# A change to a kernel

A Trainium2 kernel in Tile for eight cores. Each change is traced through the code before it is run; then its result is given, and at the end why.

## The inputs

From the reference program:

~~~python
D_MODEL = 1024
BATCH = 1
SEQ = 1024
DEPTH = 2
N_A_LAYERS = DEPTH // 2
N_B_LAYERS = DEPTH - N_A_LAYERS
CHUNK = 128
GMLP_WIDTH = 2 * D_MODEL
GMLP_GROUPS = 8
N_HEADS = 16
HEAD_DIM = D_MODEL // N_HEADS
D_FF = 4 * D_MODEL
Q_BLOCK = 128
MOD_INIT = 0.5
EPS = 1e-6
kernel_name = "yoco_gmlp_stickbreaking_hybrid"
_drawn_inputs = setup_float32
def setup_float32(seed: int = 0) -> dict:
    key = jax.random.key(0)
    ks = jax.random.split(key, 20)
    D = D_MODEL
    W = GMLP_WIDTH
    def nrm(k, shape, s):
        return jax.random.normal(k, shape, jnp.float32) * s
    return {
        "x": nrm(ks[0], (BATCH, SEQ, D), 1.0),
        "c": nrm(ks[1], (BATCH, D), 1.0),
        "mod_w": nrm(ks[2], (DEPTH, D, 6 * D), MOD_INIT * D ** -0.5),
        "mod_b": nrm(ks[3], (DEPTH, 6 * D), 0.02),
        "norm_g": 1.0 + nrm(ks[4], (DEPTH, 2, D), 0.02),
        "mlp_w_up": nrm(ks[5], (DEPTH, D, D_FF), D ** -0.5),
        "mlp_w_down": nrm(ks[6], (DEPTH, D_FF, D), D_FF ** -0.5),
        "a_w_in": nrm(ks[7], (N_A_LAYERS, D, 2 * W), D ** -0.5),
        "a_v_norm_g": 1.0 + nrm(ks[8], (N_A_LAYERS, W), 0.02),
        "a_w_spatial": nrm(ks[9], (N_A_LAYERS, GMLP_GROUPS, CHUNK, CHUNK), CHUNK ** -0.5),
        "a_b_spatial": 1.0 + nrm(ks[10], (N_A_LAYERS, GMLP_GROUPS, CHUNK), 0.02),
        "a_w_out": nrm(ks[11], (N_A_LAYERS, W, D), W ** -0.5),
        "kv_mod_w": nrm(ks[12], (D, 2 * D), MOD_INIT * D ** -0.5),
        "kv_mod_b": nrm(ks[13], (2 * D,), 0.02),
        "kv_norm_g": 1.0 + nrm(ks[14], (D,), 0.02),
        "kv_w": nrm(ks[15], (D, 2 * D), D ** -0.5),
        "k_norm_g": 1.0 + nrm(ks[16], (HEAD_DIM,), 0.02),
        "b_w_q": nrm(ks[17], (N_B_LAYERS, D, D), D ** -0.5),
        "q_norm_g": 1.0 + nrm(ks[18], (N_B_LAYERS, HEAD_DIM), 0.02),
        "b_w_out": nrm(ks[19], (N_B_LAYERS, D, D), D ** -0.5),
    }
def setup_float32(seed=0):
    import zlib
    import numpy as np
    out = dict(_drawn_inputs(seed))
    spreads = {}
    factors = {'norm_g': 2.775,
     'a_v_norm_g': 8.0,
     'a_b_spatial': 7.583,
     'kv_mod_b': 6.496,
     'kv_norm_g': 8.0,
     'k_norm_g': 8.0,
     'q_norm_g': 8.0}
    for name, (base, spread) in spreads.items():
        noise = np.random.default_rng([zlib.crc32(name.encode()), seed]).standard_normal(out[name].shape)
        drawn = base * np.exp(spread * noise) if base else spread * noise
        out[name] = __import__('jax').numpy.asarray(drawn.astype(out[name].dtype))
    for name, factor in factors.items():
        out[name] = (out[name] * factor).astype(out[name].dtype)
    return out
def setup_inputs():
    return {k: jnp.asarray(v).astype(jnp.bfloat16) for k, v in setup_float32(0).items()}
~~~

## The kernel

This version passes the check below. Parts that the changes do not touch are left out, as marked.

~~~python
from contextlib import ExitStack
import concourse.bass as bass
from concourse import mybir
from concourse.masks import make_identity
ACT = mybir.ActivationFunctionType
ALU = mybir.AluOpType
ENG = mybir.EngineType
BF = mybir.dt.bfloat16
F16 = mybir.dt.float16
F32 = mybir.dt.float32
G = [list(range(8))]
EPS = 1e-6
NEG = -1e30
ALL8 = ("core_a", "core_b", "hbm")
def input_shard_spec():
    return {
        "mlp_w_up": (None, None, ALL8),
        "mlp_w_down": (None, ALL8, None),
        "a_w_spatial": (None, ALL8, None, None),
        "a_b_spatial": (None, ALL8, None),
        "a_v_norm_g": (None, ALL8),
        "a_w_out": (None, ALL8, None),
        "b_w_q": (None, None, ALL8),
        "b_w_out": (None, ALL8, None),
    }
def kernel(tc, ins, outs):
    nc = tc.nc
    out = outs[0]
    pid = nc.sync.partition_id()
    with ExitStack() as es:
        const = es.enter_context(tc.sbuf_pool(name="const", bufs=1))
        wp = es.enter_context(tc.sbuf_pool(name="wp", bufs=1))
        act = es.enter_context(tc.sbuf_pool(name="act", bufs=2))
        mwp_stack = ExitStack()
        mwp = mwp_stack.enter_context(tc.sbuf_pool(name="mwp", bufs=1))
        pp = es.enter_context(tc.psum_pool(name="pp", bufs=4))
        pa = es.enter_context(tc.psum_pool(name="pa", bufs=2))
        def dep(inst, on, sync):
            kind = mybir.DependencyClass.Sync if sync else mybir.DependencyClass.NoSync
            tc.add_manual_dep(inst.ins, on.ins.name,
                              mybir.DependencyInfo(kind, mybir.DependencyReason.DATA), reason="order")
        def rows128(ap):
            return ap.rearrange("(k p) -> k p", p=128)
        def kp(ap):
            return ap.rearrange("(k p) c -> p k c", p=128)
        mw, modb = {}, {}
        def load_mod(i, src, bsrc, n, off, gate=None, pool=mwp, tag=None):
            mw[i] = pool.tile([128, 8, 128 * n], BF, name=f"mw{i}", tag=tag or f"mw{i}")
            modb[i] = const.tile([8, 128], BF, name=f"modb{i}")
            d = nc.sync.dma_start(out=mw[i][:], in_=kp(src)[:, :, bass.ds(pid * (128 * n) + off, 128 * n)])
# ... lines 51 to 87 stand in the diff
        w_out = wp.tile([128, 2, 1024], BF, name="w_out")
        def load_up(l, gate):
            if l == 1:
                up[l] = wp.tile([128, 8, 512], BF, name=f"up{l}")
            dep(nc.sync.dma_start(out=up[l][:], in_=kp(ins["mlp_w_up"][l, :, :])), gate, True)
        def load_dn(l, gate):
            if l == 1:
# ... lines 95 to 108 stand in the diff
        make_identity(nc, ident[:])
        ident16 = const.tile([128, 128], F16, name="ident16")
        onesD = const.tile([128, 128], BF, name="onesD")
        nc.vector.memset(onesD[:], 1.0 / 1024)
        bones = const.tile([128, 128], BF, name="bones")
        nc.vector.memset(bones[:], 0.0)
        for e in range(2):
            nc.vector.memset(bones[64 * e:64 * e + 64, 64 * e:64 * e + 64], 1.0 / 64)
        def mask(name, dt, op, fill, base, cm):
            t = const.tile([128, 128], dt, name=name)
            nc.gpsimd.memset(t[:], 0.0 if fill else 1.0)
            nc.gpsimd.affine_select(out=t[:], in_=t[:], compare_op=op, fill=fill, base=base,
                                    pattern=[[-cm, 128]], channel_multiplier=cm)
            return t
        tri = mask("tri", BF, ALU.is_ge, 0.0, 0, 1)
        tric = mask("tric", BF, ALU.is_gt, 0.0, 0, -1)
        negm = mask("negm", BF, ALU.is_gt, NEG, 0, -1)
        keep = mask("keep", F16, ALU.is_gt, 0.0, 0, -1)
        nc.gpsimd.tensor_copy(ident16[:], ident[:])
        epsb = const.tile([128, 1], F32, name="epsb")
        nc.vector.memset(epsb[:], EPS)
        def ps_mm(dtype=F32, shape=(128, 512)):
            return pp.tile(list(shape), dtype, name="mm")
        def exchange(dst, src, stream, **word):
            reducing = "reduce" in word
            with tc.collective(replica_groups=G, shared_outs=[dst], shared_ins=[src] if reducing else [],
                               sems=1, stream=stream) as cc:
                inc = cc.remote_dma_broadcast_einops(dst, src, remote_sem=cc.sems[0], **word)
                cc.wait_inc(cc.sems[0], inc, acquire=[dst], acquire_for_writing=[src] if reducing else [])
            return cc.last_trigger
        def allgather(dst, src, stream):
            return exchange(dst, src, stream, repeat="R p f -> S p R f")
        def rscatter(dst, src, stream):
            return exchange(dst, src, stream, reduce="R p (S a) f -> S p (a f)", op=ALU.add, sizes={"S": 8})
        def alltoall(dst, src, stream):
            return exchange(dst, src, stream, rearrange="R p S f -> S p R f")
        def rsqrt(dst, src, scale, w):
            x = act.tile([128, 64], F32, name="rx")[:, 0:w]
            nc.vector.tensor_scalar(x, src, scale, EPS, ALU.mult, ALU.add)
            i = act.tile([128, 64], mybir.dt.int32, name="ri")[:, 0:w]
            nc.vector.tensor_scalar(i, x.bitcast(mybir.dt.int32), 1, None, ALU.arith_shift_right)
            nc.vector.tensor_scalar(i, i, -1.0, 1597463007.0, ALU.mult, ALU.add)
            y = i.bitcast(F32)
            t = act.tile([128, 64], F32, name="rt")[:, 0:w]
            for it in range(3):
                nc.vector.tensor_tensor(t, y, y, ALU.mult)
# ... lines 155 to 173 stand in the diff
            return a[:]
        xT = []
        pending = {0: [], 1: []}
        def absorb(h):
            for kind, t, k0, nk in pending[h]:
                x = xT[h][:, k0:k0 + nk, :].rearrange("p k f -> p (k f)")
                if kind == "fold":
                    nc.vector.tensor_tensor(x, x, t, ALU.add)
                else:
                    ps = ps_mm()
                    for r in range(8):
# ... lines 185 to 205 stand in the diff
                nc.vector.tensor_tensor(own[:], xa[:], s.unsqueeze(2).to_broadcast([128, 8, 64]), ALU.add)
            every = act.tile([128, 8, 512], BF, name="nall")
            trig = allgather(every[:], own[:].rearrange("p k f -> p (k f)"), "AB"[h])
            return every, trig
        cnt = [0]
        def evict_scaled(dst, ps, g, dve_every=2):
            cnt[0] += 1
            if cnt[0] % dve_every:
                nc.scalar.activation(dst, ps, ACT.Copy, scale=g)
            else:
                nc.vector.tensor_scalar(dst, ps, g, None, ALU.mult)
        def rf(t):
            return t.rearrange("p (r f) -> p r f", r=8)
        def project(h, lhs, rhss, gate, pieces=1, a2a=False, hooks={}):
            n, nk = len(rhss), 8 // pieces
            trig = None
            parts = act.tile([128, pieces, 8, 64 * nk], BF, name="part")
            if a2a:
                recvs = act.tile([128, pieces, 8, 64 * nk], BF, name="recv", tag="hT", bufs=1)
            for k in range(8):
                if k % nk == 0:
                    part = parts[:, k // nk, :, :]
                ps = ps_mm()
# ... lines 229 to 231 left out
                evict_scaled(part[:, :, 64 * kk:64 * kk + 64], rf(ps[:]), gate[:, k:k + 1])
                if kk == nk - 1:
                    if a2a:
                        red = recvs[:, k // nk, :, :]
                        trig = alltoall(red, part, "AB"[h])
                    else:
                        red = act.tile([128, 64 * nk], BF, name=f"red{nk}")
                        red = red[:]
                        trig = rscatter(red, part, "AB"[h])
                    pending[h].append(("a2a" if a2a else "fold", red, k - kk, nk))
                if k in hooks:
                    hooks[k]()
            return trig
        def mlp(h, l, every, gate, hooks={}, **kw):
            hid = act.tile([128, 4, 512], BF, name="hid")
            for i in range(4):
                ps = ps_mm()
# ... lines 249 to 277 stand in the diff
                ps = ps_mm()
# ... lines 279 to 285 stand in the diff
                    sq = mwp.tile([128, 256], BF, name="vsq", bufs=2)
                    if n % 2:
                        nc.scalar.activation(sq[:], vg[:, n, :], ACT.Square, accum_out=vss[:, n:n + 1])
                    else:
                        nc.vector.scalar_tensor_tensor(sq[:], vg[:, n, :], 1.0, vg[:, n, :], ALU.mult, ALU.mult,
# ... lines 291 to 314 stand in the diff
                    nc.tensor.matmul(ps[:, 128 * n:128 * n + 128], g["vg"][:, n, 128 * i:128 * i + 128],
                                     wsn[:, n, :], start=True, stop=True)
                z = mwp.tile([128, 4, 128], F32, name="zg", bufs=2)
                nc.vector.scalar_tensor_tensor(z[:], ps[:].rearrange("p (n t) -> p n t", n=4),
                                               vecs2[:, 8 + i:9 + i],
                                               bsp[:].unsqueeze(1).to_broadcast([128, 4, 128]),
                                               ALU.mult, ALU.add)
                nc.vector.tensor_tensor(g["uz"][:, i, :], z[:].rearrange("p n t -> p (n t)"), g["u"][:, i, :], ALU.mult)
        def gmlp_out(h, **kw):
            uz = gs[h]["uz"]
            return project(h, lambda i, k: w_out[:, i, 128 * k:128 * k + 128], [uz[:, i, :] for i in range(2)],
                           g1_0, **kw)
        qT = const.tile([128, 1024], BF, name="qT")
        kT = const.tile([128, 1024], BF, name="kT")
        vT = const.tile([128, 1032], F32, name="vT")
# ... lines 330 to 372 stand in the diff
            sps = [mwp.tile([128, 8, 512], BF, name=f"sp{e}", tag=("mw1", "sp1")[e]) for e in range(2)]
            for e, j in order:
                c0 = max(0, (j - 4 * h) * 128)
                diag = j >= 4 * h
                z = pa.tile([128, 512], F32, name="az", bufs=3)
                nc.tensor.matmul(z[:, c0:512], kT[64 * e:64 * e + 64, 128 * j:128 * j + 128],
                                 qT[64 * e:64 * e + 64, 512 * h + c0:512 * h + 512],
                                 start=True, stop=not diag)
                if diag:
# ... lines 382 to 389 stand in the diff
            def av(e, j):
                c0, wt = wts.pop((e, j))
                nc.tensor.matmul(po[64 * e:64 * e + 64, c0:512], dv[:, j, 64 * e:64 * e + 64], wt[:, c0:512],
                                 start=(j == nj - 1), stop=(j == 0), skip_group_check=True)
            for n, (e, j) in enumerate(order):
                c0 = max(0, (j - 4 * h) * 128)
                diag = j >= 4 * h
                if j < nj - 1:
                    cp = max(0, (j + 1 - 4 * h) * 128)
                    nc.tensor.matmul(acc[e][:, cp:512], tric[:], sp[e, j + 1][:, cp:512], start=False, stop=False,
                                     skip_group_check=True)
                nc.tensor.matmul(acc[e][:, c0:512], tri[:], sp[e, j][:, c0:512], start=(j == nj - 1), stop=(j == 0),
                                 skip_group_check=True)
                if n >= 2:
                    av(*order[n - 2])
                wt = act.tile([128, 512], F16, name="wt", bufs=4)
                nc.scalar.activation(wt[:, c0:512], acc[e][:, c0:512], ACT.Exp, scale=-1.0)
                if diag:
                    nc.vector.tensor_tensor(wt[:, c0:c0 + 128], wt[:, c0:c0 + 128], keep[:], ALU.mult)
# ... lines 409 to 412 left out
            nc.vector.tensor_tensor(oT[:], po[:], vT[:, 512 * h + 7:512 * h + 519], ALU.add)
            return project(h, lambda i, k: wo[:, k, :], [oT[:]], g1_1)
        def final(h):
            for q in range(2):
                mine = [p for p in pending[h] if p[3] == 4 and p[2] == 4 * q]
                if mine:
                    rest = [p for p in pending[h] if p not in mine]
                    pending[h] = mine
                    absorb(h)
                    pending[h] = rest
                else:
                    absorb(h)
                xb = act.tile([128, 4, 64], BF, name="xb")
                nc.vector.tensor_copy(xb[:], xT[h][:, 4 * q:4 * q + 4, :])
                rows = act.tile([64, 512], BF, name="rows")
                ps = ps_mm(BF, (64, 512))
                for k in range(4):
                    nc.tensor.transpose(ps[:, 128 * k:128 * k + 128], xb[:, k, :], ident[:])
                nc.vector.tensor_copy(rows[:], ps[:])
                fin = act.tile([64, 8, 512], BF, name="fin", tag="nall")
                allgather(fin[:], rows[:], "AB"[h])
# ... lines 434 to 545 stand in the diff
~~~

## The check

Each version is built for the chip and then run in the instruction-level simulator with its race detector on. The run must end, and the outputs must be finite and agree with the reference within bounds. A version can fail by a data race, a semaphore race, a deadlock, NaN or inf, wrong values, a read of memory that it has not written, or a refusal by the build. The simulator fills memory that was never written with NaN and refuses most reads of bytes that still belong to an earlier tile. Tile gives a tile its slot at its first write; tiles of one tag take their slots in the order in which the code first writes them, while other ready work may be reordered; a deadlock over slots is found when the kernel is built. The race detector takes semaphore waits and drains, with what follows from them, as order. Queue order serves between TensorE's matmuls and transposes, except in the row-tile case below; on another engine it does not order a compute instruction's write after an earlier compute instruction's read, whatever the distance. It also counts as data races, when nothing orders them, two engines on one PSUM bank and 32-partition quadrant, reads included; two matmuls from different row tiles of one tiling mode into one bank and quadrant; and two Pool instructions in which different Q7 cores both read or both write the same 16 partitions, the cores being counted from each operand's start partition. A wait on an engine's compute instruction covers its earlier compute instructions. Most reads of SBUF or PSUM bytes last written under another tensor's name are refused, padding included.

## Change 1, to the kernel above

~~~diff
--- before.py
+++ after.py
@@ -51,37 +51,24 @@
             if gate is not None:
                 dep(d, gate, True)
             nc.sync.dma_start(out=modb[i][0:n, :], in_=rows128(bsrc[bass.ds(pid * (128 * n) + off, 128 * n)]))
-        vec = const.tile([64, 128], BF, name="vec")
-        nc.vector.memset(vec[:], 0.0)
+        cvec = const.tile([8, 128], BF, name="cvec")
+        vec = const.tile([32, 128], BF, name="vec")
+        vec2 = const.tile([32, 128], BF, name="vec2")
         xrow = act.tile([128, 4, 1024], BF, name="xrow", tag="hk", bufs=1)
-        nc.scalar.dma_start(out=vec[0:8, :], in_=rows128(ins["c"][0, :]))
-        load_mod(0, ins["mod_w"][0, :, :], ins["mod_b"][0, :], 2, 0)
-        for n in range(2):
-            nc.scalar.dma_start(out=xrow[:, 2 * n:2 * n + 2, :],
-                                in_=ins["x"][0, 256 * n:256 * n + 256, :].rearrange("(n p) d -> p n d", p=128))
-        nc.scalar.dma_start(out=vec[8:40, :], in_=rows128(ins["norm_g"][:, :, :].flatten()))
         xr = const.tile([128, 1024], BF, name="xr")
-        for h in (1, 0):
-            nc.sync.dma_start(out=xr[64 * h:64 * h + 64, :],
-                              in_=ins["x"][0, bass.ds(pid * 64 + 512 * h, 64), :])
         w_in = wp.tile([128, 8, 512], BF, name="w_in")
         w_in_d = kp(ins["a_w_in"][0, :, :])
-        for s in (1, 0):
-            nc.sync.dma_start(out=w_in[:, :, 256 * s:256 * s + 256],
-                              in_=w_in_d[:, :, bass.ds(pid * 256 + 2048 * s, 256)])
         ws = const.tile([128, 128], BF, name="ws")
-        nc.sync.dma_start(out=ws[:], in_=ins["a_w_spatial"][0, 0, :, :])
         bsp = const.tile([128, 128], BF, name="bsp")
-        nc.sync.dma_start(out=bsp[:], in_=ins["a_b_spatial"][0, 0, :].partition_broadcast(128))
-        vec2 = const.tile([64, 128], BF, name="vec2")
+        def load_x(eng, n):
+            eng.dma_start(out=xrow[:, 2 * n:2 * n + 2, :],
+                          in_=ins["x"][0, 256 * n:256 * n + 256, :].rearrange("(n p) d -> p n d", p=128))
+        nc.scalar.dma_start(out=cvec[:], in_=rows128(ins["c"][0, :]))
+        load_x(nc.scalar, 0)
+        nc.scalar.dma_start(out=vec[:], in_=rows128(ins["norm_g"][:, :, :].flatten()))
         nc.vector.memset(vec2[:], 0.0)
-        nc.sync.dma_start(out=vec2[0:8, :], in_=rows128(ins["kv_norm_g"][:]))
-        nc.sync.dma_start(out=vec2[8:10, :], in_=rows128(ins["a_v_norm_g"][0, :]))
-        for e in range(2):
-            nc.sync.dma_start(out=vec2[10:11, 64 * e:64 * e + 64], in_=ins["k_norm_g"][:].unsqueeze(0))
-            nc.sync.dma_start(out=vec2[11:12, 64 * e:64 * e + 64], in_=ins["q_norm_g"][:, :])
         up, dn = {}, {}
-        wq = wkv = wo = None
+        wqkv = wo = None
         for l in range(1):
             up[l] = wp.tile([128, 8, 512], BF, name=f"up{l}")
             dn[l] = wp.tile([128, 4, 1024], BF, name=f"dn{l}")
@@ -95,14 +82,13 @@
                 dn[l] = wp.tile([128, 4, 1024], BF, name=f"dn{l}")
             dep(nc.sync.dma_start(out=dn[l][:], in_=kp(ins["mlp_w_down"][l, :, :])), gate, True)
         def load_qkv(gate):
-            nonlocal wq, wkv, wo
+            nonlocal wqkv, wo
             w = wp.tile([128, 8, 512], BF, name="wqkvo", tag="w_in")
-            wq, wkv = w[:, :, 384:512], w[:, :, 0:256]
-            wo = w[:, :, 256:384]
-            dep(nc.sync.dma_start(out=wq, in_=kp(ins["b_w_q"][0, :, :])), gate, True)
+            wqkv, wo = w[:, :, 0:384], w[:, :, 384:512]
+            dep(nc.sync.dma_start(out=w[:, :, 256:384], in_=kp(ins["b_w_q"][0, :, :])), gate, True)
             kvd = kp(ins["kv_w"][:, :])
             for s in range(2):
-                nc.sync.dma_start(out=wkv[:, :, 128 * s:128 * s + 128],
+                nc.sync.dma_start(out=w[:, :, 128 * s:128 * s + 128],
                                   in_=kvd[:, :, bass.ds(pid * 128 + 1024 * s, 128)])
             nc.sync.dma_start(out=wo, in_=ins["b_w_out"][0, :, :].rearrange("p (k c) -> p k c", k=8))
         ident = const.tile([128, 128], BF, name="ident")
@@ -155,19 +141,36 @@
                 nc.vector.scalar_tensor_tensor(t, t, -0.5, x, ALU.mult, ALU.mult)
                 y2 = dst if it == 2 else y
                 nc.vector.scalar_tensor_tensor(y2, t, 1.5, y, ALU.add, ALU.mult)
-        def gemv(i, n):
+        def gemv(*groups):
+            tot = sum(n for _, n in groups)
+            i0 = groups[0][0]
             ps = ps_mm(F32, (128, 8))
-            for b in range(n):
-                for k in range(8):
-                    nc.tensor.matmul(ps[:, b:b + 1], mw[i][:, k, 128 * b:128 * b + 128], cT[:, k:k + 1],
-                                     start=(k == 0), stop=False)
-                nc.tensor.matmul(ps[:, b:b + 1], modb[i][0:n, :], ident[0:n, b:b + 1], start=False, stop=True)
-            mine = const.tile([128, n], F32, name=f"mm_{i}")
-            nc.vector.tensor_copy(mine[:], ps[:, 0:n])
-            every = const.tile([128, 8, n], F32, name=f"me_{i}")
+            o = 0
+            for i, n in groups:
+                for b in range(n):
+                    for k in range(8):
+                        nc.tensor.matmul(ps[:, o + b:o + b + 1], mw[i][:, k, 128 * b:128 * b + 128], cT[:, k:k + 1],
+                                         start=(k == 0), stop=False)
+                    nc.tensor.matmul(ps[:, o + b:o + b + 1], modb[i][0:n, :], ident[0:n, b:b + 1],
+                                     start=False, stop=True)
+                o += n
+            mine = const.tile([128, tot], F32, name=f"mm_{i0}")
+            nc.vector.tensor_copy(mine[:], ps[:, 0:tot])
+            every = const.tile([128, 8, tot], F32, name=f"me_{i0}")
             allgather(every[:], mine[:], "s")
-            flat = every[:].rearrange("p r b -> p (r b)")
-            return [flat[:, 8 * v:8 * v + 8] for v in range(n)]
+            def vectors():
+                res, o = [], 0
+                for i, n in groups:
+                    if len(groups) == 1:
+                        flat = every[:].rearrange("p r b -> p (r b)")
+                    else:
+                        t = const.tile([128, 8, n], F32, name=f"mv_{i}")
+                        nc.vector.tensor_copy(t[:], every[:, :, o:o + n])
+                        flat = t[:].rearrange("p r b -> p (r b)")
+                    res += [flat[:, 8 * v:8 * v + 8] for v in range(n)]
+                    o += n
+                return res
+            return vectors
         def scaled(dst_name, sc, g):
             a = const.tile([128, 8], F32, name=dst_name)
             nc.vector.scalar_tensor_tensor(a[:], sc, 1.0, g, ALU.add, ALU.mult)
@@ -185,21 +188,29 @@
                         nc.tensor.matmul(ps[:, 0:64 * nk], ident[:], t[:, r, :], start=(r == 0), stop=(r == 7))
                     nc.vector.tensor_tensor(x, x, ps[:, 0:64 * nk], ALU.add)
             pending[h] = []
-        def norm(h, a=None, s=None):
+        def rsqrt_act(dst, src, scale):
+            nc.scalar.activation(dst, src, ACT.Ln, scale=scale, bias=epsb[:])
+            nc.scalar.activation(dst, dst, ACT.Exp, scale=-0.5)
+        nst = {}
+        def norm_a(h, a=None):
             absorb(h)
             sq = act.tile([128, 8, 64], BF, name="nsq", bufs=1)
             nc.scalar.activation(sq[:], xT[h][:], ACT.Square)
+            xa = None
             if a is not None:
                 xa = act.tile([128, 8, 64], F32, name="nxa", bufs=1)
                 nc.vector.tensor_tensor(xa[:], xT[h][:], a.unsqueeze(2).to_broadcast([128, 8, 64]), ALU.mult)
+            nst[h] = sq, xa
+        def norm_b(h, s=None):
+            sq, xa = nst[h]
             ps = ps_mm(F32, (128, 64))
             for k in range(8):
                 nc.tensor.matmul(ps[:], onesD[:], sq[:, k, :], start=(k == 0), stop=(k == 7))
             rstd = act.tile([128, 64], F32, name="nrstd")
-            rsqrt(rstd[:], ps[:], 1.0, 64)
+            rsqrt_act(rstd[:], ps[:], 1.0)
             rb = rstd[:].unsqueeze(1).to_broadcast([128, 8, 64])
             own = act.tile([128, 8, 64], BF, name="nown")
-            if a is None:
+            if s is None:
                 nc.vector.tensor_tensor(own[:], xT[h][:], rb, ALU.mult)
             else:
                 nc.vector.tensor_tensor(xa[:], xa[:], rb, ALU.mult)
@@ -249,29 +260,15 @@
                 for k in range(8):
                     nc.tensor.matmul(rf(ps[:]), up[l][:, k, 128 * i:128 * i + 128],
                                      every[:, :, 64 * k:64 * k + 64], start=(k == 0), stop=(k == 7))
-                if i % 2:
-                    r = act.tile([128, 512], F32, name="relu")
-                    nc.scalar.activation(r[:], ps[:], ACT.Relu)
-                    nc.scalar.activation(hid[:, i, :], r[:], ACT.Square)
-                else:
-                    r = act.tile([128, 512], F32, name="relu")
-                    nc.scalar.activation(r[:], ps[:], ACT.Relu)
-                    nc.vector.tensor_tensor(hid[:, i, :], r[:], r[:], ALU.mult)
+                r = act.tile([128, 512], F32, name="relu")
+                nc.scalar.activation(r[:], ps[:], ACT.Relu)
+                nc.vector.tensor_tensor(hid[:, i, :], r[:], r[:], ALU.mult)
                 if ("up", i) in hooks:
                     hooks["up", i]()
             return project(h, lambda i, k: dn[l][:, i, 128 * k:128 * k + 128], [hid[:, i, :] for i in range(4)],
                            gate, hooks=hooks, **kw)
-        def modulate(every, a, s, name, on_act=False):
-            hT = act.tile([128, 8, 512], BF, name=name, bufs=1)
-            for k in range(8):
-                src = every[:, :, 64 * k:64 * k + 64]
-                if on_act:
-                    nc.scalar.activation(rf(hT[:, k, :]), src, ACT.Identity, bias=s[:, k:k + 1], scale=a[:, k:k + 1])
-                else:
-                    nc.vector.tensor_scalar(rf(hT[:, k, :]), src, a[:, k:k + 1], s[:, k:k + 1], ALU.mult, ALU.add)
-            return hT
         gs = {}
-        def gmlp_v(h, hT):
+        def gmlp_v(h, rows, cols, view):
             vg = mwp.tile([128, 4, 256], BF, name="vg", bufs=2)
             vss = mwp.tile([128, 4], F32, name="vss", bufs=2)
             for n2 in range(2):
@@ -279,7 +276,7 @@
                 for n in (2 * n2, 2 * n2 + 1):
                     o = ps[:, 256 * (n % 2):256 * (n % 2) + 256]
                     for k in range(8):
-                        nc.tensor.matmul(o, hT[:, k, 128 * n:128 * n + 128], w_in[:, k, 256:512],
+                        nc.tensor.matmul(o, rows(k, n), w_in[:, k, 256:512],
                                          start=(k == 0), stop=(k == 7))
                 nc.scalar.activation(vg[:, 2 * n2:2 * n2 + 2, :].rearrange("p a b -> p (a b)"), ps[:], ACT.Gelu)
                 for n in (2 * n2, 2 * n2 + 1):
@@ -291,24 +288,27 @@
                                                        accum_out=vss[:, n:n + 1])
             vse = mwp.tile([128, 8, 4], F32, name="vse", bufs=2)
             trig = allgather(vse[:], vss[:], "s")
-            gs[h] = dict(vg=vg, vse=vse, hT=hT, u=mwp.tile([128, 2, 512], BF, name="u", bufs=2),
+            gs[h] = dict(vg=vg, vse=vse, cols=cols, view=view, u=mwp.tile([128, 2, 512], BF, name="u", bufs=2),
                          uz=mwp.tile([128, 2, 512], BF, name="uz", bufs=2))
             return trig
         def gmlp_u(h, i):
             g = gs[h]
             ps = ps_mm()
             for k in range(8):
-                nc.tensor.matmul(ps[:], w_in[:, k, 128 * i:128 * i + 128], g["hT"][:, k, :],
+                nc.tensor.matmul(g["view"](ps[:]), w_in[:, k, 128 * i:128 * i + 128], g["cols"](k),
                                  start=(k == 0), stop=(k == 7))
             nc.scalar.activation(g["u"][:, i, :], ps[:], ACT.Gelu)
-        def gmlp_z(h):
+        def gmlp_s(h):
             g = gs[h]
             vr = mwp.tile([128, 4], F32, name="vr", bufs=2)
             nc.vector.tensor_reduce(vr[:], g["vse"][:].rearrange("p r n -> p n r"), mybir.AxisListType.X, ALU.add)
             rsqrt(vr[:], vr[:], 1.0 / 2048, 4)
-            wsn = mwp.tile([128, 4, 128], BF, name="wsn", bufs=2)
+            g["wsn"] = wsn = mwp.tile([128, 4, 128], BF, name="wsn", bufs=2)
             for n in range(4):
                 nc.vector.tensor_scalar(wsn[:, n, :], wsT[:], vr[:, n:n + 1], None, ALU.mult)
+        def gmlp_z(h):
+            g = gs[h]
+            wsn = g["wsn"]
             for i in range(2):
                 ps = ps_mm()
                 for n in range(4):
@@ -330,43 +330,64 @@
         dv = const.tile([128, 8, 128], F16, name="dv")
         rk = const.tile([128, 8, 2], F32, name="rk")
         nc.gpsimd.memset(vT[:, 0:8], 0.0)
+        sh1_1 = sc1_1 = g1_1 = sh2_1 = sc2_1 = g2_1 = kv_sh = kv_sc = a1_1 = a2_1 = akv = None
+        bqkv = const.tile([128, 3], F32, name="bqkv")
+        def fold_modulation():
+            hl = const.tile([128, 2, 8, 2], BF, name="hl")
+            for i, s in enumerate((kv_sh, sh1_1)):
+                nc.vector.tensor_copy(hl[:, i, :, 0], s)
+                nc.vector.tensor_tensor(hl[:, i, :, 1], s, hl[:, i, :, 0], ALU.subtract)
+            ps = ps_mm(F32, (128, 3, 2))
+            for i in range(3):
+                for k in range(8):
+                    nc.tensor.matmul(ps[:, i, :], wqkv[:, k, 128 * i:128 * i + 128], hl[:, i // 2, k, :],
+                                     start=(k == 0), stop=(k == 7))
+            nc.vector.tensor_reduce(bqkv[:], ps[:], mybir.AxisListType.X, ALU.add)
+            for k in range(8):
+                nc.vector.tensor_scalar(wqkv[:, k, 0:256], wqkv[:, k, 0:256], akv[:, k:k + 1], None, ALU.mult)
+                nc.vector.tensor_scalar(wqkv[:, k, 256:384], wqkv[:, k, 256:384], a1_1[:, k:k + 1], None, ALU.mult)
         def qkv(h, e):
-            hk = modulate(e, akv, kv_sh, "hk")
-            hq = modulate(e, a1_1, sh1_1, "hT", on_act=True)
-            ps = ps_mm()
-            for k in range(8):
-                nc.tensor.matmul(ps[:], wkv[:, k, 0:128], hk[:, k, :], start=(k == 0), stop=(k == 7))
+            def proj(i):
+                ps = ps_mm()
+                for k in range(8):
+                    nc.tensor.matmul(rf(ps[:]), wqkv[:, k, 128 * i:128 * i + 128], e[:, :, 64 * k:64 * k + 64],
+                                     start=(k == 0), stop=(k == 7))
+                return ps
+            ps = proj(0)
             sqk = act.tile([128, 512], BF, name="qsq")
-            nc.scalar.activation(sqk[:], ps[:], ACT.Square)
-            nc.vector.tensor_copy(kT[:, 512 * h:512 * h + 512], ps[:])
-            pq = ps_mm()
-            for k in range(8):
-                nc.tensor.matmul(pq[:], wq[:, k, :], hq[:, k, :], start=(k == 0), stop=(k == 7))
+            nc.scalar.activation(sqk[:], ps[:], ACT.Square, bias=bqkv[:, 0:1])
+            nc.vector.tensor_scalar(kT[:, 512 * h:512 * h + 512], ps[:], bqkv[:, 0:1], gqk[:], ALU.add, ALU.mult)
+            pq = proj(2)
             sq = act.tile([128, 512], BF, name="qsq")
-            nc.scalar.activation(sq[:], pq[:], ACT.Square)
+            nc.scalar.activation(sq[:], pq[:], ACT.Square, bias=bqkv[:, 2:3])
             ks = ps_mm(F32, (128, 8))
             for n in range(4):
                 nc.tensor.matmul(ks[:, 2 * n:2 * n + 2], sqk[:, 128 * n:128 * n + 128], bones[:, 0:128:64],
                                  start=True, stop=True)
-            rsqrt(rk[:, 4 * h:4 * h + 4, :].rearrange("p a b -> p (a b)"), ks[:], 1.0, 8)
+            rsqrt_act(rk[:, 4 * h:4 * h + 4, :].rearrange("p a b -> p (a b)"), ks[:], 1.0)
+            pv = ps_mm()
+            for k in range(4):
+                nc.tensor.matmul(rf(pv[:]), wqkv[:, k, 128:256], e[:, :, 64 * k:64 * k + 64],
+                                 start=(k == 0), stop=False)
             ss = ps_mm()
             nc.tensor.matmul(ss[:], bones[:], sq[:], start=True, stop=True)
             rs = act.tile([128, 512], F32, name="qrs", bufs=1)
-            nc.scalar.activation(rs[:], ss[:], ACT.Ln, bias=epsb[:])
-            nc.scalar.activation(rs[:], rs[:], ACT.Exp, scale=-0.5)
-            nc.vector.scalar_tensor_tensor(qT[:, 512 * h:512 * h + 512], pq[:], gqk[:], rs[:], ALU.mult, ALU.mult)
-            ps = ps_mm()
-            for k in range(8):
-                nc.tensor.matmul(ps[:], wkv[:, k, 128:256], hk[:, k, :], start=(k == 0), stop=(k == 7))
+            rsqrt_act(rs[:], ss[:], 1.0)
+            for k in range(4, 8):
+                nc.tensor.matmul(rf(pv[:]), wqkv[:, k, 128:256], e[:, :, 64 * k:64 * k + 64],
+                                 start=False, stop=(k == 7))
+            nc.vector.scalar_tensor_tensor(qT[:, 512 * h:512 * h + 512], pq[:], bqkv[:, 2:3], rs[:], ALU.add, ALU.mult)
             o = 8 + 512 * h
-            nc.vector.tensor_copy(vT[:, o:o + 512], ps[:])
+            nc.vector.tensor_scalar(vT[:, o:o + 512], pv[:], bqkv[:, 1:2], None, ALU.add)
             d = act.tile([128, 512], F16, name="dvT", bufs=1)
             nc.vector.tensor_tensor(d[:], vT[:, o - 1:o + 511], vT[:, o:o + 512], ALU.subtract)
-            pt = ps_mm(F16, (128, 4, 128))
-            for n in range(4):
-                nc.tensor.transpose(pt[:, n, :], d[:, 128 * n:128 * n + 128], ident16[:])
-            nc.vector.tensor_copy(dv[:, 4 * h:4 * h + 4, :], pt[:])
-        def attention(h, mid=None):
+            def transpose_dv():
+                pt = ps_mm(F16, (128, 4, 128))
+                for n in range(4):
+                    nc.tensor.transpose(pt[:, n, :], d[:, 128 * n:128 * n + 128], ident16[:])
+                nc.vector.tensor_copy(dv[:, 4 * h:4 * h + 4, :], pt[:])
+            return transpose_dv
+        def attention(h, early, mid):
             nj = 4 * h + 4
             order = [(e, j) for j in range(nj - 1, -1, -1) for e in range(2)]
             sp = {}
@@ -382,8 +403,8 @@
                     nc.tensor.matmul(z[:, c0:c0 + 128], ident[:], negm[:], start=False, stop=True)
                 sp[e, j] = sps[e][:, j, :]
                 nc.scalar.activation(sp[e, j][:, c0:512], z[:, c0:512], ACT.Softplus, scale=rk[:, j, e:e + 1])
-            if mid:
-                mid()
+            early()
+            mid()
             po = pa.tile([128, 512], F32, name="ao", bufs=1)
             acc = [pa.tile([128, 512], F32, name="az", bufs=3) for e in range(2)]
             wts = {}
@@ -434,112 +455,138 @@
                 nc.sync.dma_start(
                     out=out[0, 512 * h:512 * h + 512, 512 * q:512 * q + 512].rearrange("(r f) d -> f r d", f=64),
                     in_=fin[:])
-        with tc.manual_schedule(engines={ENG.PE, ENG.Activation, ENG.DVE}):
-            vps = ps_mm(BF, (128, 64))
-            nc.tensor.transpose(vps[:], vec[:], ident[0:64, 0:64])
+        with tc.manual_schedule(engines={ENG.PE, ENG.Activation, ENG.DVE, ENG.SP}):
+            nc.scalar.preload_act_table_set("natural_log_exp_and_others")
+            load_mod(0, ins["mod_w"][0, :, :], ins["mod_b"][0, :], 2, 0)
+            load_x(nc.sync, 1)
+            nc.sync.dma_start(out=w_in[:, :, 256:512], in_=w_in_d[:, :, bass.ds(pid * 256 + 2048, 256)])
+            for h in (1, 0):
+                nc.sync.dma_start(out=xr[64 * h:64 * h + 64, :],
+                                  in_=ins["x"][0, bass.ds(pid * 64 + 512 * h, 64), :])
+            nc.sync.dma_start(out=w_in[:, :, 0:256], in_=w_in_d[:, :, bass.ds(pid * 256, 256)])
+            nc.sync.dma_start(out=ws[:], in_=ins["a_w_spatial"][0, 0, :, :])
+            nc.sync.dma_start(out=bsp[:], in_=ins["a_b_spatial"][0, 0, :].partition_broadcast(128))
+            nc.sync.dma_start(out=vec2[8:10, :], in_=rows128(ins["a_v_norm_g"][0, :]))
+            cps = ps_mm(BF, (128, 64))
+            nc.tensor.transpose(cps[:, 0:8], cvec[:], ident[0:8, 0:8])
             cT = const.tile([128, 8], BF, name="cT")
-            nc.vector.tensor_copy(cT[:], vps[:, 0:8])
-            vecs = const.tile([128, 64], F32, name="vecs")
+            nc.vector.tensor_copy(cT[:], cps[:, 0:8])
+            mod0 = gemv((0, 2))
+            vps = ps_mm(BF, (128, 32))
+            nc.tensor.transpose(vps[:], vec[:], ident[0:32, 0:32])
+            vecs = const.tile([128, 32], F32, name="vecs")
             nc.vector.tensor_copy(vecs[:], vps[:])
-            sh1_0, sc1_0 = gemv(0, 2)
             def ng(l, i):
-                o = 8 + (2 * l + i) * 8
+                o = (2 * l + i) * 8
                 return vecs[:, o:o + 8]
             xss = const.tile([128, 4], F32, name="xss")
-            for n in range(4):
-                sq = mwp.tile([128, 1024], BF, name="xsq", tag="zg", bufs=2)
-                if n % 2 == 0:
-                    nc.scalar.activation(sq[:], xrow[:, n, :], ACT.Square, accum_out=xss[:, n:n + 1])
+            xrs = const.tile([128, 4], F32, name="xrs")
+            xps = [ps_mm(BF, (128, 2, 512)) for _ in range(4)]
+            for m in range(2):
+                for n in (2 * m, 2 * m + 1):
+                    sq = mwp.tile([128, 1024], BF, name="xsq", tag="zg", bufs=2)
+                    if n % 2 == 0:
+                        nc.scalar.activation(sq[:], xrow[:, n, :], ACT.Square, accum_out=xss[:, n:n + 1])
+                    else:
+                        nc.vector.scalar_tensor_tensor(sq[:], xrow[:, n, :], 1.0, xrow[:, n, :], ALU.mult, ALU.mult,
+                                                       accum_out=xss[:, n:n + 1])
+                rsqrt_act(xrs[:, 2 * m:2 * m + 2], xss[:, 2 * m:2 * m + 2], 1.0 / 1024)
+                for n in (2 * m, 2 * m + 1):
+                    nc.vector.tensor_scalar(xrow[:, n, :], xrow[:, n, :], xrs[:, n:n + 1], None, ALU.mult)
+                    for k in range(8):
+                        nc.tensor.transpose(xps[k // 2][:, k % 2, 128 * n:128 * n + 128],
+                                            xrow[:, n, 128 * k:128 * k + 128], ident[:])
+            sh1_0, sc1_0 = mod0()
+            a1_0 = scaled("a1_0", sc1_0, ng(0, 0))
+            hT0 = act.tile([128, 8, 512], BF, name="hT", bufs=1)
+            for k in range(8):
+                src = xps[k // 2][:, k % 2, :]
+                if k % 5 not in (1, 3):
+                    nc.vector.tensor_scalar(hT0[:, k, :], src, a1_0[:, k:k + 1], sh1_0[:, k:k + 1], ALU.mult, ALU.add)
                 else:
-                    nc.vector.scalar_tensor_tensor(sq[:], xrow[:, n, :], 1.0, xrow[:, n, :], ALU.mult, ALU.mult,
-                                                   accum_out=xss[:, n:n + 1])
-            xps = ps_mm(BF, (128, 8, 128))
-            for k in range(8):
-                nc.tensor.transpose(xps[:, k, :], xr[:, 128 * k:128 * k + 128], ident[:])
-            xrs = const.tile([128, 4], F32, name="xrs")
-            rsqrt(xrs[:], xss[:], 1.0 / 1024, 4)
-            for n in range(4):
-                nc.vector.tensor_scalar(xrow[:, n, :], xrow[:, n, :], xrs[:, n:n + 1], None, ALU.mult)
+                    nc.scalar.activation(hT0[:, k, :], src, ACT.Identity, bias=sh1_0[:, k:k + 1],
+                                         scale=a1_0[:, k:k + 1])
             for h in range(2):
                 t = const.tile([128, 8, 64], F32, name=f"xT{h}")
                 xT.append(t)
-            nc.scalar.copy(xT[1][:], xps[:, :, 64:128])
-            x1, x1_trig = norm(1)
-            nc.scalar.copy(xT[0][:], xps[:, :, 0:64])
-            dep(nc.sync.dma_start(out=w_out[:], in_=kp(ins["a_w_out"][0, :, :])), x1_trig, True)
-            load_mod(1, ins["mod_w"][0, :, :], ins["mod_b"][0, :], 4, 2048)
-            a1_0 = scaled("a1_0", sc1_0, ng(0, 0))
-            hT0 = act.tile([128, 8, 512], BF, name="hT", bufs=1)
+            rps = ps_mm(BF, (128, 8, 128))
             for k in range(8):
-                ps = ps_mm(BF)
-                for n in range(4):
-                    nc.tensor.transpose(ps[:, 128 * n:128 * n + 128], xrow[:, n, 128 * k:128 * k + 128], ident[:])
-                if k % 2:
-                    nc.vector.tensor_scalar(hT0[:, k, :], ps[:], a1_0[:, k:k + 1], sh1_0[:, k:k + 1], ALU.mult, ALU.add)
-                else:
-                    nc.scalar.activation(hT0[:, k, :], ps[:], ACT.Identity, bias=sh1_0[:, k:k + 1],
-                                         scale=a1_0[:, k:k + 1])
-            vps = ps_mm(BF, (128, 64))
-            nc.tensor.transpose(vps[:], vec2[:], ident[0:64, 0:64])
-            vecs2 = const.tile([128, 64], F32, name="vecs2")
-            nc.vector.tensor_copy(vecs2[:], vps[:])
-            gqk = const.tile([128, 1], F32, name="gqk")
-            nc.vector.scalar_tensor_tensor(gqk[:], vecs2[:, 10:11], 0.125, vecs2[:, 11:12], ALU.mult, ALU.mult)
+                nc.tensor.transpose(rps[:, k, :], xr[:, 128 * k:128 * k + 128], ident[:])
+            nc.scalar.copy(xT[1][:], rps[:, :, 64:128])
+            norm_a(1, a1_0)
+            x1, x1_trig = norm_b(1, sh1_0)
+            nc.vector.tensor_copy(xT[0][:], rps[:, :, 0:64])
+            load_mod(1, ins["mod_w"][0, :, :], ins["mod_b"][0, :], 4, 2048, gate=x1_trig)
+            nc.sync.dma_start(out=w_out[:], in_=kp(ins["a_w_out"][0, :, :]))
+            vps2 = ps_mm(BF, (128, 32))
             wps = ps_mm(BF, (128, 128))
             nc.tensor.transpose(wps[:], ws[:], ident[:])
             wsT = const.tile([128, 128], BF, name="wsT")
             nc.vector.tensor_copy(wsT[:], wps[:])
             nc.gpsimd.affine_select(out=wsT[:], in_=wsT[:], compare_op=ALU.is_ge, fill=0.0, base=0,
                                     pattern=[[1, 128]], channel_multiplier=-1)
-            vt0 = gmlp_v(0, hT0)
+            vt0 = gmlp_v(0, lambda k, n: hT0[:, k, 128 * n:128 * n + 128], lambda k: hT0[:, k, :], lambda t: t)
             load_up(0, vt0)
+            nc.sync.dma_start(out=vec2[0:8, :], in_=rows128(ins["kv_norm_g"][:]))
+            for e in range(2):
+                nc.sync.dma_start(out=vec2[10:11, 64 * e:64 * e + 64], in_=ins["k_norm_g"][:].unsqueeze(0))
+                nc.sync.dma_start(out=vec2[11:12, 64 * e:64 * e + 64], in_=ins["q_norm_g"][:, :])
             gmlp_u(0, 0)
             gmlp_u(0, 1)
-            hT1 = modulate(x1, a1_0, sh1_0, "hk")
-            vt1 = gmlp_v(1, hT1)
+            gmlp_s(0)
+            mod1 = gemv((1, 4))
+            vt1 = gmlp_v(1, lambda k, n: x1[:, 2 * n:2 * n + 2, 64 * k:64 * k + 64],
+                         lambda k: x1[:, :, 64 * k:64 * k + 64], rf)
             load_mod(2, ins["mod_w"][1, :, :], ins["mod_b"][1, :], 3, 0, gate=vt1, pool=wp, tag="up1")
             load_mod(4, ins["mod_w"][1, :, :], ins["mod_b"][1, :], 3, 3072, pool=wp, tag="dn1")
+            nc.tensor.transpose(vps2[:], vec2[:], ident[0:32, 0:32])
+            vecs2 = const.tile([128, 32], F32, name="vecs2")
+            nc.vector.tensor_copy(vecs2[:], vps2[:])
+            gqk = const.tile([128, 1], F32, name="gqk")
+            nc.vector.scalar_tensor_tensor(gqk[:], vecs2[:, 10:11], 0.125, vecs2[:, 11:12], ALU.mult, ALU.mult)
             gmlp_z(0)
-            g1_0, sh2_0, sc2_0, g2_0 = gemv(1, 4)
+            g1_0, sh2_0, sc2_0, g2_0 = mod1()
             a2_0 = scaled("a2_0", sc2_0, ng(0, 1))
             gmlp_u(1, 0)
-            p0 = gmlp_out(0)
+            p0 = gmlp_out(0, hooks={4: lambda: gmlp_s(1)})
             load_dn(0, p0)
+            gmlp_z(1)
             gmlp_u(1, 1)
-            gmlp_z(1)
-            p1 = gmlp_out(1)
-            m0, t = norm(0, a2_0, sh2_0)
-            load_mod(3, ins["kv_mod_w"][:, :], ins["kv_mod_b"][:], 2, 0, gate=t, tag="mw0")
             hold = {}
+            def m0():
+                hold["m0"], t = norm_b(0, sh2_0)
+                load_mod(3, ins["kv_mod_w"][:, :], ins["kv_mod_b"][:], 2, 0, gate=t, tag="mw0")
+            gmlp_out(1, hooks={3: lambda: norm_a(0, a2_0), 5: m0})
             def n1():
-                hold["m1"], t = norm(1, a2_0, sh2_0)
+                hold["m1"], t = norm_b(1, sh2_0)
                 load_qkv(t)
-            p0 = mlp(0, 0, m0, g2_0, hooks={("up", 3): n1})
+            p0 = mlp(0, 0, hold["m0"], g2_0, hooks={("up", 1): lambda: norm_a(1, a2_0), ("up", 2): n1})
+            mod2 = gemv((2, 3), (4, 3), (3, 2))
             load_up(1, p0)
+            def q0():
+                hold["q0"], t = norm_b(0)
             def vectors1():
-                hold["mod"] = gemv(2, 3) + gemv(4, 3)
-                hold["kv"] = gemv(3, 2)
-            def q0():
-                hold["q0"], t = norm(0)
-            p1 = mlp(1, 0, hold["m1"], g2_0, hooks={("up", 3): q0, ("up", 2): vectors1})
+                nonlocal sh1_1, sc1_1, g1_1, sh2_1, sc2_1, g2_1, kv_sh, kv_sc, a1_1, a2_1, akv
+                sh1_1, sc1_1, g1_1, sh2_1, sc2_1, g2_1, kv_sh, kv_sc = mod2()
+                a1_1 = scaled("a1_1", sc1_1, ng(1, 0))
+                a2_1 = scaled("a2_1", sc2_1, ng(1, 1))
+                akv = scaled("akv", kv_sc, vecs2[:, 0:8])
+                fold_modulation()
+            p1 = mlp(1, 0, hold["m1"], g2_0, hooks={("up", 2): lambda: norm_a(0), ("up", 3): q0, 2: vectors1})
             load_dn(1, p1)
-            sh1_1, sc1_1, g1_1, sh2_1, sc2_1, g2_1 = hold["mod"]
-            kv_sh, kv_sc = hold["kv"]
-            a1_1 = scaled("a1_1", sc1_1, ng(1, 0))
-            a2_1 = scaled("a2_1", sc2_1, ng(1, 1))
-            akv = scaled("akv", kv_sc, vecs2[:, 0:8])
-            nc.scalar.preload_act_table_set("natural_log_exp_and_others")
-            qkv(0, hold["q0"])
+            tv = qkv(0, hold["q0"])
             def q1():
-                hold["q1"], t = norm(1)
-            attention(0, q1)
-            qkv(1, hold["q1"])
+                norm_a(1)
+                hold["q1"], t = norm_b(1)
+            attention(0, tv, q1)
+            tv = qkv(1, hold["q1"])
             def m0n():
-                hold["m0"], t = norm(0, a2_1, sh2_1)
-            attention(1, m0n)
+                norm_a(0, a2_1)
+                hold["m0"], t = norm_b(0, sh2_1)
+            attention(1, tv, m0n)
             def m1n():
-                hold["m1"], t = norm(1, a2_1, sh2_1)
-            mlp(0, 1, hold["m0"], g2_1, hooks={("up", 3): m1n})
+                hold["m1"], t = norm_b(1, sh2_1)
+            mlp(0, 1, hold["m0"], g2_1, hooks={("up", 2): lambda: norm_a(1, a2_1), ("up", 3): m1n})
             mlp(1, 1, hold["m1"], g2_1, hooks={("up", 3): lambda: final(0)}, pieces=2, a2a=True)
             final(1)
         mwp_stack.close()
~~~

### Trace

1. Hunks in order.
- Setup: `vec` [64,128] becomes `cvec` [8,128] and `vec` [32,128]; `vec2` becomes [32,128]; most SP loads move into the scheduled block.
- `load_qkv`: one tile, tag `w_in`, holding K at 0:128, V at 128:256, Q at 256:384, `wo` at 384:512.
- `gemv` takes groups, does one allgather and returns a closure.
- `norm` splits into `norm_a`/`norm_b` with `nst`; `rsqrt_act` uses Ln/Exp.
- `mlp` squares only on DVE; `modulate` is removed; `gmlp_v`/`gmlp_u` take views; `gmlp_s` leaves `gmlp_z`.
- `fold_modulation` and `bqkv` are new; `qkv` is rewritten and returns `transpose_dv`; `attention` gains `early`.
- Main block: SP joins the manual schedule; four `xps` banks, `rps`, a late-written `vps2`, and new hooks.

2. Who writes the small vectors? `norm_g` has 2·2·1024 = 4096 = 32·128 values, so its DMA fills `vec`. `cvec` is filled by `c`. `vec2` is memset whole, then rows 8:10, 0:8, 10 and 11 are loaded, all ahead of `nc.tensor.transpose(vps2[:], vec2[:], ident[0:32, 0:32])`. `ng` now starts at `(2 * l + i) * 8`, matching the removal of c's eight rows; its last slice ends at 32. `cps` is written and read only in 0:8.

3. PSUM slots of `mm`, four banks. `cps`, the mod0 `ps` and `vps` are each copied out by DVE before any `xps` eviction. The four `xps` are [128,2,512] BF = 2048 bytes, one bank each, and take all four slots. `rps` then needs a freed one: `xps[0]` frees after hT0 k=0 and k=1, which depend on mod0 and `vecs`, not on `rps`. `vps2` is created before `wps` but first written after `gmlp_v(1)`; a slot is taken at first write, so it holds no bank meanwhile. No slot cycle appears.

4. Do DVE and ACT collide on `xps`? The test `k % 5 not in (1, 3)` sends k=0,2,4,5,7 to DVE and 1,3,6 to ACT, so `xps[0]`, `xps[1]` and `xps[3]` each have readers on both engines. The Trainium skill's PSUM page counts two engines reading one bank and quadrant as a collision. Each bank is one Tile tensor, however, and Tile serializes any same-bank pair of engines within a tensor. The two `rps` copies, `nc.scalar.copy` and `nc.vector.tensor_copy`, are ordered likewise.

5. `gemv((2, 3), (4, 3), (3, 2))`: columns 0–2, 3–5, 6–7 of `ps` [128,8]. Each start clears bits of finished columns only; data stays, and the bias matmul follows within its own column. `every` is [128,8,8]; `vectors` copies `every[:, :, o:o + n]` into a dense [128,8,n], whose flat index r·n+b is channel block r·n+b, matching the 128·n columns per core. The eight results unpack as sh1, sc1, g1, sh2, sc2, g2, kv_sh, kv_sc, the load order. For a single group the flat view is unchanged.

6. SP in program order: can it block itself? `load_mod(1)` waits on `x1_trig`, which needs `xr` and `mw0`, loaded earlier. `load_up(0, vt0)` needs `w_in` 256:512, also earlier. `load_mod(3)` waits on m0's trigger, reusing `mw0` after mod0. `load_qkv` waits on n1's trigger and on `w_in`, last read by `gmlp_u(1, 1)`. `load_up(1, p0)` needs `mw2`'s slot, released by mod2, whose `mw3` load sits ahead on SP. `load_dn(1)` follows, `mw4` being read by the same gemv. Every edge points backward.

7. `nall` has two slots. x1 takes one and lives until `gmlp_u(1, 1)`. m0 takes the other at k=5 of `gmlp_out(1)`. m1 at ("up",2) takes x1's, already read. q0 comes at ("up",3) of the second mlp, after m0's last read; q1 takes m1's; later m0 takes q0's after `qkv(0)`; later m1 takes q1's after `qkv(1)`. The two `fin` tiles come after the ("up",3) matmuls of m1. `nsq`/`nxa` have one buffer each: every `norm_a` is followed by its own `norm_b` before the next `norm_a`, with `xa` non-None exactly where `s` is passed.

8. Do the hooks absorb data too soon? `norm_a(0)` at k=3 of `gmlp_out(1)` consumes pending from `gmlp_out(0)`; `norm_a(1)` at ("up",1) consumes `gmlp_out(1)`; `norm_a(0)` at ("up",2) of the second mlp consumes the first mlp. DVE waits on collectives whose sources are earlier on every core. `gmlp_s(1)` at k=4 needs `vt1`, triggered before, and `gmlp_z(1)` reads its `wsn` later.

9. x1 in `gmlp_v`: second-half modulation is now `norm_a(1, a1_0)` plus `norm_b(1, sh1_0)`. `x1[:, 2 * n:2 * n + 2, 64 * k:64 * k + 64]` is [128,2,64], tokens 128n..128n+127 in order; n=3 uses r=6,7. Is a stationary operand with two free dims legal? SBUF operands carry several step/count pairs per the Trainium skill's SBUF page, and 128 columns result. The builder's own shape check is not visible. `gmlp_u` writes `rf(ps[:])` [128,8,64], matching `cols`.

10. `fold_modulation`, called at k=2 of `mlp(1, 0)`: `wqkv` was set by n1 in the previous mlp and mod2 was issued. `hl` holds s as high and low bf16 parts; `ps[:, i, :]` gets [128,2] for i=0,1 with kv_sh and i=2 with sh1_1 (`i // 2`). The reduce over the last axis sums the parts. Only then are weights scaled in place: 0:256 by akv, 256:384 by a1_1, per row channel (k,p), leaving `wo` alone. Tile orders the write after the PE reads. Thus W·diag(a) on normalized x plus W·shift equals the old modulation; weight rounding replaces the old activation rounding.

11. `qkv`: Square takes the bias before the square, giving (k+b)². kT becomes (ps+b)·gqk and qT becomes (pq+b)·rs; gqk moved from q to k, leaving the product unchanged, and `rk` excludes it as before. The two pointer scalars are both F32. Five mm tiles (ps, pq, ks, pv, ss): ss takes ps's bank after its Square and kT reads. `pv` stays open across `ss`, but in its own bank, so no start clears its bits. `vT` adds its bias before the difference `d`.

12. `early()` runs `transpose_dv` before `av` first reads `dv`; the single `dvT` buffer is rewritten only in `qkv(1)`, after `attention(0)`. `epsb` is memset before `rsqrt_act`. Names assigned by `nonlocal` exist at kernel level as None before `vectors1` runs, which precedes `qkv` and `attention`.

13. Space: `const` grows by some hundreds of bytes; `act` loses the hk use after xrow and gains no tag. Growth is small.

14. No fault follows from the printed lines. The riskiest access is the long-lived x1 read as a strided stationary operand, closed by the two-slot `nall` order in step 7 and the index match in step 9. Remaining doubt lies in builder acceptance of that operand and in rounding after folding. The forecast is a pass.

Verdict before the run: it passes the check (chance of passing: 83 in 100).

### Result

The version was refused by the build.

~~~text
AssertionError: matmul: the stationary operand (lhsT) lowers to [[4096, 128], [512, 2], [1, 64]], which must be a [K, M] pattern with exactly one free dimension (got 3 dims including the partition dim); slice or rearrange lhsT so its free dims merge (the compiler back end: "RHS AP can only have one free dimension")
~~~

## Trying a fix

The message's lhsT pattern [[4096, 128], [512, 2], [1, 64]] is `x1[:, 2 * n:2 * n + 2, 64 * k:64 * k + 64]`: a row of `every` holds 8·512 = 4096 elements, two cores' blocks lie 512 apart, and 64 elements are taken from each. 512 is not 64, so the two free dims cannot merge. The second `gmlp_v` call of the change passes this slice as stationary operand; before, `modulate` wrote a dense `hT1`. Step 9 asked about this operand but left it open. A repair has to supply one free dim. Taking each core's block in its own matmul, M=64, into its own 64 PSUM partitions does so and still reads the gathered `x1` directly, without another tile or copy. The other printed `e[:, :, ...]` and `cols` reads are moving operands, like the accepted `every[:, :, ...]` in `mlp`.

~~~diff
--- before.py
+++ after.py
@@ -269,5 +269,5 @@
                            gate, hooks=hooks, **kw)
         gs = {}
-        def gmlp_v(h, rows, cols, view):
+        def gmlp_v(h, w, rows, cols, view):
             vg = mwp.tile([128, 4, 256], BF, name="vg", bufs=2)
             vss = mwp.tile([128, 4], F32, name="vss", bufs=2)
@@ -275,8 +275,9 @@
                 ps = ps_mm()
                 for n in (2 * n2, 2 * n2 + 1):
-                    o = ps[:, 256 * (n % 2):256 * (n % 2) + 256]
-                    for k in range(8):
-                        nc.tensor.matmul(o, rows(k, n), w_in[:, k, 256:512],
-                                         start=(k == 0), stop=(k == 7))
+                    for e in range(128 // w):
+                        o = ps[w * e:w * e + w, 256 * (n % 2):256 * (n % 2) + 256]
+                        for k in range(8):
+                            nc.tensor.matmul(o, rows(k, n, e), w_in[:, k, 256:512],
+                                             start=(k == 0), stop=(k == 7))
                 nc.scalar.activation(vg[:, 2 * n2:2 * n2 + 2, :].rearrange("p a b -> p (a b)"), ps[:], ACT.Gelu)
                 for n in (2 * n2, 2 * n2 + 1):
@@ -526,5 +527,5 @@
             nc.gpsimd.affine_select(out=wsT[:], in_=wsT[:], compare_op=ALU.is_ge, fill=0.0, base=0,
                                     pattern=[[1, 128]], channel_multiplier=-1)
-            vt0 = gmlp_v(0, lambda k, n: hT0[:, k, 128 * n:128 * n + 128], lambda k: hT0[:, k, :], lambda t: t)
+            vt0 = gmlp_v(0, 128, lambda k, n, e: hT0[:, k, 128 * n:128 * n + 128], lambda k: hT0[:, k, :], lambda t: t)
             load_up(0, vt0)
             nc.sync.dma_start(out=vec2[0:8, :], in_=rows128(ins["kv_norm_g"][:]))
@@ -536,5 +537,5 @@
             gmlp_s(0)
             mod1 = gemv((1, 4))
-            vt1 = gmlp_v(1, lambda k, n: x1[:, 2 * n:2 * n + 2, 64 * k:64 * k + 64],
+            vt1 = gmlp_v(1, 64, lambda k, n, e: x1[:, 2 * n + e, 64 * k:64 * k + 64],
                          lambda k: x1[:, :, 64 * k:64 * k + 64], rf)
             load_mod(2, ins["mod_w"][1, :, :], ins["mod_b"][1, :], 3, 0, gate=vt1, pool=wp, tag="up1")
~~~

Each stationary slice is now [128, 64] with one free dim. Block 2n+e lands on partitions 64e to 64e+63, which keeps the token order. The groups run one after another, and a start clears bits of its own two quadrants, where only finished columns stand. K stays 128, so no row tiles arise, and `av` already writes 64-partition outputs this way. No tile is added. The risk left is a second fault in the large change that the build refusal hid. Chance of passing: 73 in 100.

The patched version read memory that it had not written, or went out of bounds.

~~~text
concourse.bass_interp.WorkerFailure: Worker process crashed during simulation: 1 (exit code 1), 2 (exit code 1), 3 (exit code 1), 4 (exit code 1), 5 (exit code 1), 6 (exit code 1), 7 (exit code 1), 8 (exit code 1)
Worker 1 raised RuntimeError: Attempt to read data for sbuf tensor u_557 (id: 79) accessed memory that's uninitialized
(The other workers' errors are in this exception's `raised`, and on stderr.)
~~~

### A second try, on top of the first

The first fault is gone: the version builds and runs, and a second one that the refusal hid now shows. Worker 1 reads `u_557` where it was never written; the number is not in the code, but `u` is the gMLP tile of `gs[h]`, of two slices, one written by each `gmlp_u(h, i)`. `gmlp_z(h)` reads both through `g["u"][:, i, :]` in its last multiply. For h=0 both writers come first. For h=1 the change moved `gmlp_z(1)` ahead of `gmlp_u(1, 1)`, so `u[:, 1, :]` is read unwritten, and Tile, which follows program order, sees no writer to wait for. A repair has to put the write first. Swapping the two calls restores the old order of that pair, while `gmlp_s(1)` keeps its new hook. Splitting `gmlp_z` by slice would do too, with more edits.

~~~diff
--- before.py
+++ after.py
@@ -552,6 +552,6 @@
             p0 = gmlp_out(0, hooks={4: lambda: gmlp_s(1)})
             load_dn(0, p0)
+            gmlp_u(1, 1)
             gmlp_z(1)
-            gmlp_u(1, 1)
             hold = {}
             def m0():
~~~

Both slices of `u` are written before `gmlp_z(1)` reads them; `wsn` comes earlier, from `gmlp_s(1)` at k=4 of `gmlp_out(0)`. `x1` and `w_in` are read for the last time by `gmlp_u(1, 1)`, still ahead of m0, m1 and `load_qkv`, so no slot order turns round. No tile or bank is added. The later half of the change, with `fold_modulation` and the new `qkv`, may not have been reached yet, so a race or rounding there is the main risk. Chance of passing: 77 in 100.

The patched version passed the check.

The last run confirms that the swap cures the unwritten read and, with the 64-wide stationary slices of the first try, that the version passes; it was not run on a chip. The patches give up the direct 128-token operand, now two matmuls per `n` and `k` for h=1, and the placing of `gmlp_z(1)` ahead of `gmlp_u(1, 1)`. They add no dependency beyond what the data needs, though the slice-0 part of `gmlp_z(1)`, which does not read `u[:, 1, :]`, now stands behind `gmlp_u(1, 1)` in program order too. The other hunks were tested only together.

## Why change 1 failed

Two rules decide the case. The first comes from the build's own message: a stationary operand must have one free dimension; a moving operand may keep several, as `every[:, :, 64 * k:64 * k + 64]` in `mlp` does in the passing version. Before the change `modulate` protected these lines by writing a dense `hT` before `gmlp_v` read it.

The second fault stood behind the refusal. Tile orders a read after the writes that precede it in program order, so a slice must be written by earlier code; the simulator fills memory never written with NaN and refused the read. Before the change `gmlp_u(1, 1)` stood ahead of `gmlp_z(1)` and supplied that write.

On a chip. The build refuses this version, so no program exists and nothing reaches a chip.

The trace in hindsight. Step 9 went wrong. It reached the very operand, `x1[:, 2 * n:2 * n + 2, 64 * k:64 * k + 64]`, and asked whether a stationary operand with two free dims is legal. It then answered from the general statement that SBUF operands carry several step/count pairs, a rule about operands at large that does not settle what the build accepts in that role. It noted that the builder's shape check was not visible; step 14 named builder acceptance as a remaining doubt, yet called the access closed by index order and `nall` slots and forecast a pass.

The printed code gave a warning: every stationary operand in the passing version shown has one free dimension, while among the two matmul inputs a three-dimensional view such as `every[:, :, 64 * k:64 * k + 64]` stands only as the moving operand. The new line was the first to put such a view in the stationary role.

The second fault was missed as well. Step 8 followed `wsn` from `gmlp_s(1)` to `gmlp_z(1)` but not the other input, `g["u"][:, i, :]`; step 7 named `gmlp_u(1, 1)` only as the last reader of `x1`. Step 14's statement that no fault follows from the printed lines is therefore false: the swapped pair of calls is printed in the diff.

Step 7 is loose in one count: `final` writes two `fin` tiles for each half, so there are four and not two; its slot order matches the printed hooks.

To carry over. When a change drops a dense staging copy and feeds a gathered view straight to a matmul, write out the stationary operand's step/count list: its free dims must merge into one, while a strided moving operand may stay. When it also reorders calls, check for each moved call that every slice it reads has been written by an earlier line.
